# A change to a kernel

A Trainium2 kernel in Tile. Each change is traced through the code before it is run; then its result is given, and at the end why.

## The inputs

From the reference program:

~~~python
D_MODEL = 1024
BATCH = 1
SEQ = 2048
DEPTH = 1
PLE_DIM = 256
MLA_HEADS = 4
QK_NOPE_DIM = 128
QK_ROPE_DIM = 64
QK_HEAD_DIM = QK_NOPE_DIM + QK_ROPE_DIM
V_HEAD_DIM = 128
Q_LORA_RANK = 256
KV_LORA_RANK = 128
ROPE_THETA = 10000.0
MLA_WIDTH = MLA_HEADS * V_HEAD_DIM
Q_BLOCK = 128
MLSTM_HEADS = 4
MLSTM_HEAD_DIM = 128
MLSTM_WIDTH = MLSTM_HEADS * MLSTM_HEAD_DIM
CONV_WIDTH = 4
CHUNK = 64
D_MIX = MLA_WIDTH + MLSTM_WIDTH
IN_SIZES = (Q_LORA_RANK, KV_LORA_RANK, QK_ROPE_DIM, MLSTM_WIDTH, MLSTM_WIDTH, MLSTM_WIDTH, MLSTM_WIDTH, MLSTM_HEADS, MLSTM_HEADS)
D_IN = sum(IN_SIZES)
D_FF = ((8 * D_MODEL + 3 * 256 - 1) // (3 * 256)) * 256
EPS = 1e-6
kernel_name = "hymba_mla_mlstm_layer"
_drawn_inputs = setup_inputs
def setup_inputs(seed: int = 0) -> dict:
    key = jax.random.key(seed)
    ks = jax.random.split(key, 26)
    f32 = jnp.float32
    def nrm(k, shape, scale):
        return jax.random.normal(k, shape, f32) * scale
    def gain(k, shape):
        return 1.0 + 0.05 * jax.random.normal(k, shape, f32)
    L = DEPTH
    x = nrm(ks[0], (BATCH, SEQ, D_MODEL), 1.0)
    p = nrm(ks[1], (DEPTH, BATCH, SEQ, PLE_DIM), 1.0)
    offset = jax.random.randint(ks[2], (BATCH, 1), 0, 1024, dtype=jnp.int32)
    positions = (offset + jnp.arange(SEQ, dtype=jnp.int32)[None, :]).astype(jnp.int32)
    return {
        "x": x,
        "p": p,
        "positions": positions,
        "attn_pre_norm": gain(ks[3], (L, D_MODEL)),
        "attn_post_norm": gain(ks[4], (L, D_MODEL)),
        "w_in": nrm(ks[5], (L, D_MODEL, D_IN), D_MODEL ** -0.5),
        "q_norm": gain(ks[6], (L, Q_LORA_RANK)),
        "kv_norm": gain(ks[7], (L, KV_LORA_RANK)),
        "w_uq": nrm(ks[8], (L, Q_LORA_RANK, MLA_HEADS * QK_HEAD_DIM), Q_LORA_RANK ** -0.5),
        "w_ukv": nrm(ks[9], (L, KV_LORA_RANK, MLA_HEADS * (QK_NOPE_DIM + V_HEAD_DIM)), KV_LORA_RANK ** -0.5),
        "conv_w": nrm(ks[10], (L, CONV_WIDTH, 2 * MLSTM_WIDTH), CONV_WIDTH ** -0.5),
        "conv_b": nrm(ks[11], (L, 2 * MLSTM_WIDTH), 0.02),
        "gate_bias_i": nrm(ks[12], (L, MLSTM_HEADS), 0.1),
        "gate_bias_f": 3.0 + nrm(ks[13], (L, MLSTM_HEADS), 0.5),
        "mlstm_norm": gain(ks[14], (L, MLSTM_WIDTH)),
        "w_out": nrm(ks[15], (L, D_MIX, D_MODEL), D_MIX ** -0.5),
        "ffn_pre_norm": gain(ks[16], (L, D_MODEL)),
        "ffn_post_norm": gain(ks[17], (L, D_MODEL)),
        "w_gate": nrm(ks[18], (L, D_MODEL, D_FF), D_MODEL ** -0.5),
        "w_up": nrm(ks[19], (L, D_MODEL, D_FF), D_MODEL ** -0.5),
        "w_down": nrm(ks[20], (L, D_FF, D_MODEL), D_FF ** -0.5),
        "w_ple_proj": nrm(ks[21], (L, PLE_DIM, D_MODEL), PLE_DIM ** -0.5),
        "w_ple_gate": nrm(ks[22], (L, D_MODEL, D_MODEL), D_MODEL ** -0.5),
    }
def setup_inputs(seed=0):
    import zlib
    import numpy as np
    out = dict(_drawn_inputs(seed))
    spreads = {}
    factors = {'q_norm': 7.204,
     'kv_norm': 4.168,
     'conv_b': 28.607,
     'gate_bias_i': 200.0,
     'gate_bias_f': 30.832,
     'mlstm_norm': 8.0}
    for name, (base, spread) in spreads.items():
        noise = np.random.default_rng([zlib.crc32(name.encode()), seed]).standard_normal(out[name].shape)
        drawn = base * np.exp(spread * noise) if base else spread * noise
        out[name] = __import__('jax').numpy.asarray(drawn.astype(out[name].dtype))
    for name, factor in factors.items():
        out[name] = (out[name] * factor).astype(out[name].dtype)
    return out
~~~

## The kernel

This version passes the check below. Parts that the changes do not touch are left out, as marked.

~~~python
import math
from contextlib import ExitStack
import concourse.bass as bass
import concourse.tile as tile
from concourse import mybir
F32 = mybir.dt.float32
F32R = mybir.dt.float32r
I32 = mybir.dt.int32
AF = mybir.ActivationFunctionType
ALU = mybir.AluOpType
AX = mybir.AxisListType
PSUM = bass.MemoryType.PSUM
DRAM = bass.MemoryType.DRAM
P = 128
D = 1024
T = 2048
TB = 512
NB = T // TB
KD = D // P
# ... lines 20 to 22 left out
H = 4
# ... lines 24 to 29 left out
def two_pi_parts():
    import numpy as np
    from fractions import Fraction
    pi = Fraction("3.14159265358979323846264338327950288419716939937510582097494459")
    rest, parts = 2 * pi, []
    for _ in range(6):
        e = math.floor(math.log2(float(rest)))
        step = Fraction(2) ** (e - 10)
        part = (rest // step) * step
        parts.append(float(part))
        rest -= part
    return parts
# ... lines 42 to 48 stand in the diff
    def setup(self):
        nc, a = self.nc, self.a
        c = self.const = self.pool(self.ctx, "const")
        self.dram = self.pool(self.ctx, "dram", space=DRAM)
        def const(name, shape):
            t = c.tile(shape, F32, name=name)
            nc.scalar.dma_start(out=t, in_=a[name])
            return t
        self.vecs = const("vecs", [P, 48])
        self.ident = const("ident", [P, P])
        nc.vector.tensor_scalar(self.vecs[:, 8:10], self.vecs[:, 8:10], QK_SCALE, None, ALU.mult)
        self.convp = const("convp", [P, 40])
        self.ones = c.tile([P, P], F32, name="ones")
        nc.vector.memset(self.ones, 1.0)
        R = H * T // P
        self.cols = c.tile([P, 3, R], F32, name="g_cols")
        self.dec = c.tile([P, R], F32, name="g_dec")
        self.rmean = {}
        for n in (1024, 256, 128):
            self.rmean[n] = c.tile([P, 1], F32, name=f"rmean{n}")
# ... lines 69 to 75 stand in the diff
        self.so = [dt([H, P, 2 * TB], F32, name=f"so{i}") for i in range(2)]
        self.q_n = [dt([H, P, TB], F32, name=f"q_n{b}") for b in range(NB)]
        self.k_n = [dt([H, P, TB], F32, name=f"k_n{b}") for b in range(NB)]
        self.v_n = [dt([4, P, H * P], F32, name=f"v_n{b}") for b in range(NB)]
        self.q_r = [dt([2, P, TB], F32, name=f"q_r{b}") for b in range(NB)]
        self.k_r = [dt([64, TB], F32, name=f"k_r{b}") for b in range(NB)]
        self.mix = [dt([2 * H, P, TB], F32, name=f"mix{b}") for b in range(NB)]
        self.y1 = [dt([KD, P, TB], F32, name=f"y1_{b}") for b in range(NB)]
        self.h1 = [dt([KD, P, TB], F32, name=f"h1_{b}") for b in range(NB)]
# ... lines 85 to 91 stand in the diff
    def split(self, src, hi, lo, hi_eng="act", lo_eng="dve"):
        if hi_eng == "act":
            self.nc.scalar.copy(out=hi, in_=src)
        else:
            self.nc.vector.tensor_copy(out=hi, in_=src)
        self.tt(lo_eng, lo, src, hi.bitcast(F32), ALU.subtract)
    def mm3(self, out, w, x, start, stop):
        mm = self.nc.tensor.matmul
        mm(out, w[0], x[0], start=start, stop=False)
        mm(out, w[0], x[1], start=False, stop=False)
        mm(out, w[1], x[0], start=False, stop=stop)
    def rsqrt(self, pool, name, m, shape):
        v = self.nc.vector
        y = pool.tile(shape, F32, name=name + "_y", bufs=2)
        b = pool.tile(shape, F32, name=name + "_b", bufs=2)
        v.tensor_scalar(y.bitcast(I32), m.bitcast(I32), -0.5, MAGIC_RSQRT, ALU.mult, ALU.add)
        for _ in range(3):
            v.tensor_tensor(b, y, y, ALU.mult)
            v.scalar_tensor_tensor(b, b, -0.5, m, ALU.mult, ALU.mult)
            v.scalar_tensor_tensor(y, b, 1.5, y, ALU.add, ALU.mult)
        return y
    def rms_begin(self, pool, acc, n, name="nrm"):
        nc = self.nc
        st = self.aux()
        for j in range(4):
            nc.tensor.matmul(st[:, j:j + 1], acc[:, j * P:(j + 1) * P], self.rmean[n], start=True, stop=True)
# ... lines 118 to 142 stand in the diff
        return self.psx.tile([P, TB], F32, name="psx")
    def square_sum(self, acc, src, first, eng="pool"):
        nc, g = self.nc, self.g
        if first:
            nc.scalar.activation(out=acc, in_=src, func=AF.Square)
            return
        sq = g.tile([P, TB], F32, name="sq", bufs=self.sq_bufs)
        nc.scalar.activation(out=sq, in_=src, func=AF.Square)
        self.tt(eng, acc, acc, sq, ALU.add)
    def acc_tile(self):
        return self.g.tile([P, TB], F32, name="acc", bufs=self.acc_bufs)
    def load(self, src):
        t = self.g.tile([P, TB], F32, name="ld", bufs=self.ld_bufs)
        self.nc.sync.dma_start(out=t, in_=src)
        return t
    def x_pair(self, src, lo_eng="dve"):
        g = self.g
        hi = g.tile([P, TB], F32R, name="xh", bufs=28)
        lo = g.tile([P, TB], F32R, name="xl", bufs=28)
        self.split(src, hi, lo, "act", lo_eng)
        return hi, lo
    def w_pair(self, src, n=TB, lo_eng="dve"):
        g = self.g
        hi = g.tile([P, TB], F32R, name="wh", bufs=self.w_bufs)
        lo = g.tile([P, TB], F32R, name="wl", bufs=self.w_bufs)
        self.split(src[:, :n], hi[:, :n], lo[:, :n], "act", lo_eng)
        return hi, lo
    def w_load(self, src, n=TB):
        t = self.g.tile([P, TB], F32, name="wr", bufs=self.wr_bufs)
        self.nc.sync.dma_start(out=t[:, :n], in_=src)
        return t
    def x_ops(self, get):
        g, tt = self.g, self.tt
        ops = [[] for _ in range(7)]
# ... lines 177 to 184 stand in the diff
            ops[1].append(self.x_pair(t2, "pool"))
            ops[2].append(self.x_pair(b21, "pool"))
            tt("dve", b12, b22, b12, ALU.subtract)
            ops[3].append(self.x_pair(b12, "dve"))
            ops[4].append(self.x_pair(t1, "pool"))
            tt("dve", b21, t2, b21, ALU.subtract)
            ops[5].append(self.x_pair(b21, "dve"))
            ops[6].append(self.x_pair(b22, "pool"))
        return ops
    def w_ops(self, w1, w2):
        g, tt = self.g, self.tt
# ... lines 196 to 202 stand in the diff
        tt("dve", s2, s1, a11, ALU.subtract)
        o1 = self.w_pair(s2)
        o2 = self.w_pair(a12, lo_eng="pool")
        tt("pool", a21, a11, a21, ALU.subtract)
        o3 = self.w_pair(a21)
        o4 = self.w_pair(s1)
        o5 = self.w_pair(a22, lo_eng="pool")
        tt("dve", a12, a12, s2, ALU.subtract)
        o6 = self.w_pair(a12)
        return [o0, o1, o2, o3, o4, o5, o6]
    def strassen(self, xo, pairs, emit):
        nc, g, tt = self.nc, self.g, self.tt
        def ct():
            return g.tile([P, TB], F32, name="ct", bufs=self.ct_bufs)
        def prod(ps, w, x, kk, start, stop):
            s = slice(kk * P, (kk + 1) * P)
            self.mm3(ps, (w[0][:, s], w[1][:, s]), x[kk], start, stop)
        n = len(pairs)
        for j, (w1, w2) in enumerate(pairs):
            wo = self.w_ops(w1, w2)
            ps = [self.bank() for _ in range(7)]
            if j in (0, n - 1):
# ... lines 225 to 237 stand in the diff
            c1, u2, c2, u3, c5, c22 = (ct() for _ in range(6))
            nc.scalar.copy(out=c1, in_=p1)
            tt("dve", u2, p6, c1, ALU.add)
            nc.scalar.copy(out=c2, in_=p2)
            tt("pool", c1, c2, c1, ALU.add)
            emit(j, 0, 0, c1)
            tt("dve", u3, p7, u2, ALU.add)
            nc.scalar.copy(out=c5, in_=p5)
            tt("dve", c22, p5, u3, ALU.add)
            emit(j, 1, 1, c22)
            tt("dve", u3, u3, p4, ALU.subtract)
            emit(j, 1, 0, u3)
            tt("pool", u2, c5, u2, ALU.add)
            tt("dve", u2, p3, u2, ALU.add)
            emit(j, 0, 1, u2)
    def phase1(self):
        nc, a, V = self.nc, self.a, self.vecs
        st = ExitStack()
        with st:
            g = self.g = self.pool(st, "inp")
# ... lines 258 to 334 stand in the diff
                rot = []
                for i in range(2):
                    ps = self.bank()
                    for k in range(2):
# ... lines 339 to 345 stand in the diff
                    cs, sn = self.angles(b)
                    for z, (x, y, op) in enumerate(((0, 1, ALU.subtract), (1, 0, ALU.add))):
                        t1 = g.tile([P, TB], F32, name="ct", bufs=self.ct_bufs)
                        t2 = g.tile([P, TB], F32, name="ct", bufs=self.ct_bufs)
                        nc.vector.tensor_tensor(t1, rot[x], cs, ALU.mult)
                        nc.vector.tensor_tensor(t2, rot[y], sn, ALU.mult)
                        nc.gpsimd.tensor_tensor(t1, t1, t2, op)
                        nc.sync.dma_start(out=self.q_r[b][z], in_=t1)
                    self.rope_key(b, cs, sn)
    def angles(self, b):
        out = []
        for z in range(2):
            t = self.g.tile([P, TB], F32, name="ld", bufs=self.ld_bufs)
            for j in range(4):
                self.nc.sync.dma_start(out=t[32 * j:32 * j + 32, :], in_=self.cs[z, 32 * b:32 * b + 32, :])
            out.append(t)
        return out
    def rope_key(self, b, cs, sn):
        nc = self.nc
        tok = slice(b * TB, (b + 1) * TB)
        kc, ks = (self.g.tile([P, TB], F32, name="ld", bufs=self.ld_bufs) for _ in range(2))
        nc.sync.dma_start(out=kc[0:64], in_=self.kg[0:64, tok])
        nc.sync.dma_start(out=ks[0:32], in_=self.kg[32:64, tok])
        nc.sync.dma_start(out=ks[32:64], in_=self.kg[0:32, tok])
        nc.vector.tensor_tensor(kc[0:64], kc[0:64], cs[0:64], ALU.mult)
        nc.gpsimd.tensor_tensor(ks[0:64], ks[0:64], sn[0:64], ALU.mult)
# ... lines 372 to 410 stand in the diff
                    raws[i] = [g.tile([P, T2 + 3], F32, name="raw", bufs=2), 0]
                    raw = raws[i][0]
                    if tb == 0:
                        nc.gpsimd.memset(raw[:, 0:3], 0.0)
                    else:
                        nc.gpsimd.tensor_copy(out=raw[:, 0:3], in_=halo[:, i, :])
                raw = raws[i][0]
                nc.scalar.copy(out=raw[:, 3 + t * TB:3 + (t + 1) * TB], in_=c)
                raws[i][1] += 1
                if raws[i][1] == 2:
                    nc.gpsimd.tensor_copy(out=new_halo[:, i, :], in_=raw[:, T2:T2 + 3])
                    cw = self.convp[:, 5 * i:5 * i + 5]
                    for o in (0, TB):
                        cv = g.tile([P, TB], F32, name="cv", bufs=1)
                        nc.scalar.activation(out=cv, in_=raw[:, o:o + TB], func=AF.Identity,
                                             scale=cw[:, 0:1], bias=cw[:, 4:5])
                        for k in range(1, 4):
                            nc.vector.scalar_tensor_tensor(cv, raw[:, o + k:o + k + TB], cw[:, k:k + 1], cv,
                                                           ALU.mult, ALU.add)
                        nc.scalar.activation(out=cv, in_=cv, func=AF.Silu)
                        nc.sync.dma_start(out=self.qk[tb][i, :, o:o + TB], in_=cv)
            elif i < 16:
                nc.sync.dma_start(out=self.vT[tb][i - 12, :, t * TB:(t + 1) * TB], in_=c)
            else:
                h = i - 16
                nc.scalar.activation(out=c, in_=c, func=AF.Sigmoid)
                nc.gpsimd.tensor_tensor(c, c, V[:, 11 + h:12 + h].broadcast_to([P, TB]), ALU.mult)
# ... lines 438 to 487 stand in the diff
        with st:
            mp = self.mp = self.pool(st, "mlstm")
            self.psM = self.pool(st, "psM", bufs=2, space=PSUM)
            self.psO = self.pool(st, "psO", bufs=1, space=PSUM)
            self.psS = self.pool(st, "psS", bufs=3, space=PSUM)
            self.psT = self.pool(st, "psT", bufs=2, space=PSUM)
            self.Cst = mp.tile([P, H, 130], F32, name="Cst", bufs=2)
            nc.vector.memset(self.Cst, 0.0)
            self.mask2 = mp.tile([P, P], F32, name="mask2")
            nc.sync.dma_start(out=self.mask2, in_=a["mask_sl"])
            self.vaug = []
            for i in range(3):
                t = mp.tile([P, H, 130], F32, name=f"vaug{i}")
                nc.gpsimd.memset(t[:, :, 128:130], 1.0)
                self.vaug.append(t)
            self.attention(st)
    def gates(self):
# ... lines 505 to 507 left out
        R = H * NC
        def g(name, shape=(R, P)):
            return gp.tile(list(shape), F32, name="g_" + name, bufs=1)
        rows = []
        for _ in range(2):
            x = gp.tile([P, 4, P], F32, name="ct", bufs=self.ct_bufs)
# ... lines 514 to 516 left out
        self.rd = self.dram.tile([2, R, P], F32, name="g_rd")
        i16, f16 = rows[0:2]
        nc.sync.dma_start(out=i16, in_=self.kg[64:68].rearrange("h (c l) -> (h c) l", l=P))
        nc.sync.dma_start(out=f16, in_=self.kg[68:72].rearrange("h (c l) -> (h c) l", l=P))
        v.tensor_scalar(i16, i16, gb[:, 0:1], None, ALU.add)
        v.tensor_scalar(f16, f16, gb[:, 1:2], None, ALU.add)
        t, e = rows[2:4]
        v.scalar_tensor_tensor(t, f16, -1.0, f16, ALU.mult, ALU.max)
        act(out=e, in_=t, func=AF.Exp, scale=-1.0)
# ... lines 526 to 566 left out
    def mlstm(self, gi):
# ... lines 568 to 572 left out
        def bank():
            return self.psM.tile([P, TB], F32, name="ps_m")
# ... lines 575 to 582 left out
        for cc in range(2):
            c = 2 * gi + cc
            cs = slice(cc * P, (cc + 1) * P)
# ... lines 586 to 611 left out
            for hh in range(2):
                hs = (2 * hh, 2 * hh + 1)
                kv = bank().rearrange("p (a x) -> p a x", a=2)
# ... lines 615 to 642 left out
        for cc in range(2):
            cs = slice(cc * P, (cc + 1) * P)
# ... lines 645 to 649 left out
    def attention(self, st):
# ... lines 651 to 664 left out
        for h in range(H):
            self.kn, self.vn = [], []
            for qb in range(NB):
                self.kn.append(self.fetch(self.k_n[qb][h], "kn", 6))
                self.vn.append(self.fetch(self.v_n[qb][:, :, h * P:(h + 1) * P].rearrange("t p d -> p t d"), "vn", 6))
                if h == 0:
                    raw = ap.tile([P, TB], F32, name="araw", bufs=3)
                    for z in range(2):
                        nc.sync.dma_start(out=raw[64 * z:64 * z + 64], in_=self.k_r[qb])
                    hi, lo = (ap.tile([P, TB], F32R, name=f"kr{s}_{qb}") for s in range(2))
# ... lines 675 to 679 left out
    def fetch(self, src, name, bufs):
        ap = self.ap
        raw = ap.tile([P, TB], F32, name="araw", bufs=3)
# ... lines 683 to 686 left out
        hi = ap.tile([P, TB], F32R, name=name + "h", bufs=bufs)
        lo = ap.tile([P, TB], F32R, name=name + "l", bufs=bufs)
        self.split(raw, hi, lo, "act", "pool")
        return hi, lo
    def attend(self, h, qb):
# ... lines 692 to 695 left out
        raw = ap.tile([P, TB], F32, name="araw", bufs=3)
# ... lines 697 to 699 left out
        nc.scalar.copy(out=qr, in_=raw)
# ... lines 701 to 705 left out
        for j in range(4):
            qs = slice(j * P, (j + 1) * P)
            for c in range(nch):
                diag = c == qb
# ... lines 710 to 730 left out
        else:
            rs = ap.tile([P, 4], F32, name="rs", bufs=2)
# ... lines 733 to 739 left out
            v.tensor_tensor(fac, fac, rs.unsqueeze(2).broadcast_to([P, 4, nch]), ALU.mult)
        for c in range(nch):
            for j in range(4):
# ... lines 743 to 746 left out
                else:
                    nc.gpsimd.tensor_tensor(sl, sl, fac[:, j, c:c + 1].broadcast_to([P, w]), ALU.mult)
        o_ps = self.psO.tile([P, TB], F32, name="ps_o")
        nkt = 4 * qb + 4
        for kt in range(nkt):
            j0 = max(0, kt - 4 * qb)
            t_ps = self.psT.tile([P, TB], F32, name="ps_t")
            kc = slice((kt % 4) * P, (kt % 4 + 1) * P)
            for j in range(j0, 4):
                nc.tensor.transpose(t_ps[:, j * P:(j + 1) * P], pt[j, kt // 4][:, kc], self.ident)
            c0 = j0 * P
# ... lines 758 to 760 left out
            else:
                th = ap.tile([P, TB], F32R, name="pth", bufs=3)
                tl = ap.tile([P, TB], F32R, name="ptl", bufs=3)
                ph, pl = th[:, c0:], tl[:, c0:]
                a0, b0 = c0, 0
            nc.scalar.copy(out=ph[:, b0:], in_=t_ps[:, c0:])
            v.tensor_tensor(pl[:, b0:], t_ps[:, c0:], ph[:, b0:].bitcast(F32), ALU.subtract)
            vk = (vn[kt // 4][0][:, kc], vn[kt // 4][1][:, kc])
            self.mm3(o_ps[:, a0:], vk, (ph, pl), kt == 0, kt == nkt - 1)
        o = ap.tile([P, TB], F32, name="ao", bufs=2)
        nc.scalar.copy(out=o, in_=o_ps)
        nc.sync.dma_start(out=self.mix[qb][h], in_=o)
    def phase3(self):
        nc, a, V = self.nc, self.a, self.vecs
        st = ExitStack()
        with st:
            g = self.g = self.pool(st, "ffn")
# ... lines 778 to 784 stand in the diff
                for t in range(2):
                    accs[2 * tb + t] = self.acc_tile()
                seen = set()
                def emit(j, n, t, c):
                    b = 2 * tb + t
                    nc.sync.dma_start(out=dst[b][2 * j + n], in_=c)
                    self.square_sum(accs[b], c, b not in seen)
                    seen.add(b)
                self.strassen(xo, [(w[2 * j], w[2 * j + 1]) for j in range(nt // 2)], emit)
            acc1 = {}
            def first_norm(b, r):
                acc = self.acc_tile()
                for n in range(KD):
                    y = self.load(self.y1[b][n])
                    x = self.load(a["xT"][n, :, b * TB:(b + 1) * TB])
                    nc.vector.scalar_tensor_tensor(y, y, V[:, 16 + n:17 + n], r, ALU.mult, ALU.mult)
                    nc.vector.tensor_tensor(y, y, x, ALU.add)
                    nc.sync.dma_start(out=self.h1[b][n], in_=y)
                    self.square_sum(acc, y, n == 0)
                if b < 2:
                    self.later.append(lambda: rf.__setitem__(b, self.rms_begin(g, acc, 1024, f"rf{b}")))
                else:
                    self.rms_later(acc, 1024, lambda r: make_f(b, r))
            def make_f(b, r):
                for n in range(KD):
                    x = self.load(self.h1[b][n])
                    nc.vector.scalar_tensor_tensor(x, x, V[:, 24 + n:25 + n], r, ALU.mult, ALU.mult)
                    nc.sync.dma_start(out=self.f[b][n], in_=x)
                f_done.append(b)
            for tb in range(2):
                xo = self.x_ops(lambda k, t: self.load(self.mix[2 * tb + t][k]))
                linear(xo, a["w_out"], KD, tb, self.y1, acc1)
                for b in (2 * tb, 2 * tb + 1):
                    self.rms_later(acc1[b], 1024, lambda r, b=b: first_norm(b, r))
            for tb in range(2):
                def get(k, t):
                    b = 2 * tb + t
                    x = self.load(self.h1[b][k])
                    nc.vector.scalar_tensor_tensor(x, x, V[:, 24 + k:25 + k], r[t], ALU.mult, ALU.mult)
                    return x
# ... lines 825 to 833 left out
            for b in range(NB):
                xs = [self.x_pair(self.load(self.hf[b][k]), "pool" if k % 3 == 0 else "dve") for k in range(KF)]
                acc = self.acc_tile()
                for n in range(KD):
                    ps = self.bank()
# ... lines 839 to 847 left out
                    y = g.tile([P, TB], F32, name="ct", bufs=self.ct_bufs)
# ... lines 849 to 856 left out
    def second_norm(self, b, r):
        nc, V = self.nc, self.vecs
# ... lines 859 to 878 left out
    def embed(self, tb, xo):
        nc, a, g = self.nc, self.a, self.g
        pp = []
        for t in range(2):
            for k in range(2):
                x = self.load(a["pT"][k, :, (2 * tb + t) * TB:(2 * tb + t + 1) * TB])
                hi = g.tile([P, TB], F32R, name="acc", bufs=self.acc_bufs)
                lo = g.tile([P, TB], F32R, name="ppl", bufs=4)
# ... lines 887 to 889 left out
        def emit(j, n, t, c):
# ... lines 891 to 896 left out
            ps = self.aux()
# ... lines 898 to 904 left out
            else:
                hi, lo = xo[0][i] if i < 4 else xo[6 if t else 2][i - 4]
# ... lines 907 to 918 left out
def layout(inp):
# ... lines 920 to 931 left out
    kg = np.zeros((D, P), np.float32)
# ... lines 933 to 935 left out
    a["w_in"] = f(tiles(np.concatenate([w[:, 0:384], kg, mq, mk, mv, mo], axis=1)))
# ... lines 937 to 939 left out
    a["w_uq"] = f(tiles(np.concatenate(cols, axis=1)).transpose(1, 0, 2).reshape(P, 1536))
# ... lines 941 to 948 left out
    vecs = np.zeros((P, 48), np.float32)
# ... lines 950 to 958 left out
    a["ropec"] = f(np.tile(inv, 4)[:, None])
# ... lines 960 to 980 left out
~~~

## The check

Each version is built for the chip and then run in the instruction-level simulator with its race detector on. The run must end, and the outputs must be finite and agree with the reference within bounds. A version can fail by a data race, a semaphore race, a deadlock, NaN or inf, wrong values, a read of memory that it has not written, or a refusal by the build. The simulator fills memory that was never written with NaN and refuses most reads of bytes that still belong to an earlier tile. Tile gives a tile its slot at its first write; tiles of one tag take their slots in the order in which the code first writes them, while other ready work may be reordered; a deadlock over slots is found when the kernel is built. The race detector takes semaphore waits and drains, with what follows from them, as order. Queue order serves between TensorE's matmuls and transposes, except in the row-tile case below; on another engine it does not order a compute instruction's write after an earlier compute instruction's read, whatever the distance. It also counts as data races, when nothing orders them, two engines on one PSUM bank and 32-partition quadrant, reads included; two matmuls from different row tiles of one tiling mode into one bank and quadrant; and two Pool instructions in which different Q7 cores both read or both write the same 16 partitions, the cores being counted from each operand's start partition. A wait on an engine's compute instruction covers its earlier compute instructions. Most reads of SBUF or PSUM bytes last written under another tensor's name are refused, padding included.

## Change 1, to the kernel above

~~~diff
--- before.py
+++ after.py
@@ -42,7 +42,7 @@
 class Layer:
     def __init__(self, ctx, tc, a):
         self.ctx, self.tc, self.nc, self.a = ctx, tc, tc.nc, a
-        self.later = []
+        self.later, self.side = [], []
     def pool(self, stack, name, bufs=1, space=None):
         kw = {} if space is None else {"space": space}
         return stack.enter_context(self.tc.tile_pool(name=name, bufs=bufs, **kw))
@@ -69,7 +69,6 @@
             nc.vector.memset(self.rmean[n], 1.0 / n)
         dt = self.dram.tile
         self.lat_raw = [dt([3, P, TB], F32, name=f"lat_raw{b}") for b in range(NB)]
-        self.lat = [dt([3, P, TB], F32, name=f"lat{b}") for b in range(NB)]
         self.kg = dt([72, T], F32, name="kg")
         self.qk = [dt([8, P, 2 * TB], F32, name=f"qk{i}") for i in range(2)]
         self.vT = [dt([H, P, 2 * TB], F32, name=f"vT{i}") for i in range(2)]
@@ -85,7 +84,6 @@
         self.hf = [dt([KF, P, TB], F32, name=f"hf{b}") for b in range(NB)]
         self.y2 = [dt([KD, P, TB], F32, name=f"y2_{b}") for b in range(NB)]
         self.f = [dt([KD, P, TB], F32, name=f"f{b}") for b in range(NB)]
-        self.u = [dt([KD, P, TB], F32, name=f"u{b}") for b in range(2)]
         self.h2 = [dt([KD, P, TB], F32, name=f"h2_{b}") for b in range(NB)]
     def tt(self, eng, out, x, y, op):
         (self.nc.gpsimd if eng == "pool" else self.nc.vector).tensor_tensor(out=out, in0=x, in1=y, op=op)
@@ -118,25 +116,35 @@
         m = pool.tile([P, 4], F32, name=name + "_m", bufs=2)
         nc.vector.tensor_scalar(m, st[:, 0:4], EPS, None, ALU.add)
         return self.rsqrt(pool, name, m, [P, 4])
-    def rms_end(self, pool, y):
+    def rms_diag(self, pool, y):
+        dg = pool.tile([P, 4, P], F32, name="tt", bufs=self.tt_bufs)
+        self.nc.vector.tensor_tensor(dg, self.ident.unsqueeze(1).broadcast_to([P, 4, P]),
+                                     y.unsqueeze(2).broadcast_to([P, 4, P]), ALU.mult)
+        return dg
+    def rms_end(self, pool, y, dg=None):
         nc = self.nc
+        if dg is None:
+            dg = self.rms_diag(pool, y)
         rb = self.aux()
-        for j in range(4):
-            dg = pool.tile([P, P], F32, name="nrm_dg", bufs=1)
-            nc.vector.tensor_scalar(dg, self.ident, y[:, j:j + 1], None, ALU.mult)
-            nc.tensor.matmul(rb[:, j * P:(j + 1) * P], self.ones, dg, start=True, stop=True)
+        nc.tensor.matmul(rb, self.ones, dg.rearrange("p a b -> p (a b)"), start=True, stop=True)
         r = pool.tile([P, TB], F32, name="nrm_r", bufs=2)
         nc.scalar.copy(out=r, in_=rb)
         return r
     def rms_later(self, acc, n, then):
         def begin():
             y = self.rms_begin(self.g, acc, n)
-            self.later.append(lambda: then(self.rms_end(self.g, y)))
+            def diag():
+                dg = self.rms_diag(self.g, y)
+                self.later.append(lambda: then(self.rms_end(self.g, y, dg)))
+            self.later.append(diag)
         self.later.append(begin)
     def run_later(self):
         todo, self.later = self.later, []
         for f in todo:
             f()
+    def tick(self):
+        if self.side:
+            self.side.pop(0)()
     def bank(self):
         return self.ps.tile([P, TB], F32, name="ps")
     def aux(self):
@@ -177,8 +185,8 @@
         for kk in range(4):
             b11, b12 = get(kk, 0), get(kk, 1)
             b21, b22 = get(4 + kk, 0), get(4 + kk, 1)
-            t1 = g.tile([P, TB], F32, name="tt", bufs=2)
-            t2 = g.tile([P, TB], F32, name="tt", bufs=2)
+            t1 = g.tile([P, TB], F32, name="tt", bufs=self.tt_bufs)
+            t2 = g.tile([P, TB], F32, name="tt", bufs=self.tt_bufs)
             ops[0].append(self.x_pair(b11, "pool"))
             tt("dve", t1, b12, b11, ALU.subtract)
             tt("dve", t2, b22, t1, ALU.subtract)
@@ -196,7 +204,7 @@
         a11, a12 = self.w_load(w1[:, 0:512]), self.w_load(w1[:, 512:1024])
         a21, a22 = self.w_load(w2[:, 0:512]), self.w_load(w2[:, 512:1024])
         def tmp():
-            return g.tile([P, TB], F32, name="st", bufs=2)
+            return g.tile([P, TB], F32, name="tt", bufs=self.tt_bufs)
         s1, s2 = tmp(), tmp()
         tt("pool", s1, a21, a22, ALU.add)
         o0 = self.w_pair(a11, lo_eng="pool")
@@ -225,13 +233,16 @@
                 for kk in range(4):
                     for i in range(7):
                         prod(ps[i], wo[i], xo[i], kk, kk == 0, kk == 3)
-                    if kk == 1:
+                        if i in (2, 5):
+                            self.tick()
+                    if kk in (0, 2):
                         self.run_later()
             else:
                 for i in range(7):
                     for kk in range(4):
                         prod(ps[i], wo[i], xo[i], kk, kk == 0, kk == 3)
-                    if i == 3:
+                    self.tick()
+                    if i in (1, 3, 5):
                         self.run_later()
             self.run_later()
             p1, p6, p2, p7, p5, p4, p3 = ps
@@ -258,77 +269,156 @@
             self.ps = self.pool(st, "ps", bufs=7, space=PSUM)
             self.psx = self.pool(st, "psx", bufs=1, space=PSUM)
             self.ld_bufs, self.w_bufs, self.ct_bufs = 5, 7, 8
-            self.wr_bufs, self.acc_bufs, self.sq_bufs = 5, 2, 1
-            halo = None
-            rs, xo = {}, {}
-            def x_src(k, b):
-                return a["xT"][k, :, b * TB:(b + 1) * TB]
-            def stats(t, get):
-                acc = self.acc_tile()
-                for k in range(KD):
-                    self.square_sum(acc, get(k, t), k == 0, "pool" if k % 2 else "dve")
-                return acc
-            def next_u(t, r):
-                for k in range(KD):
-                    x = self.load(x_src(k, 2 + t))
-                    nc.vector.scalar_tensor_tensor(x, x, V[:, k:k + 1], r, ALU.mult, ALU.mult)
-                    nc.sync.dma_start(out=self.u[t][k], in_=x)
-            def next_stats(t):
-                acc = stats(t, lambda k, t: self.load(x_src(k, 2 + t)))
-                self.rms_later(acc, 1024, lambda r: next_u(t, r))
+            self.wr_bufs, self.acc_bufs, self.sq_bufs, self.tt_bufs = 5, 2, 1, 3
+            self.acc_l, self.y_l = {}, {}
+            x0, rs = self.lead()
             def ops(get):
                 def unit(k, t):
                     x = get(k, t)
                     nc.vector.scalar_tensor_tensor(x, x, V[:, k:k + 1], rs[t], ALU.mult, ALU.mult)
                     return x
                 return self.x_ops(unit)
-            self.rope_tables()
-            first = {}
-            def keep(k, t):
-                if (k, t) not in first:
-                    if k == 7:
-                        x = g.tile([P, TB], F32, name="ld", bufs=self.ld_bufs)
+            def next_x(k, t):
+                return self.load(a["xT"][k, :, (2 + t) * TB:(3 + t) * TB])
+            ys = {}
+            def next_stats():
+                for t in range(2):
+                    acc = self.acc_tile()
+                    for k in range(KD):
+                        self.square_sum(acc, next_x(k, t), k == 0, "pool" if k % 2 else "dve")
+                        yield
+                    self.later.append(lambda t=t, acc=acc: ys.__setitem__(t, self.rms_begin(g, acc, 1024, "ys")))
+            self.side = list(self.rope_steps())
+            halo = self.project(0, ops(lambda k, t: x0[k, t]), None, next_stats())
+            while 1 not in ys:
+                self.run_later()
+            rs = [self.rms_end(g, ys[t]) for t in range(2)]
+            self.queries(0)
+            xo = ops(next_x)
+            self.project(1, xo, halo, None)
+            self.queries(1)
+    def lead(self):
+        nc, a, g, V = self.nc, self.a, self.g, self.vecs
+        w, n = {}, 4
+        def weight(i, o):
+            raw = self.w_load(a["w_in"][i][:, o * 512:(o + 1) * 512])
+            if (i, o) == (3, 1):
+                hi, lo = (g.tile([P, TB], F32R, name="ct", bufs=self.ct_bufs) for _ in range(2))
+                self.split(raw, hi, lo, "act", "pool")
+                return hi, lo
+            return self.w_pair(raw, lo_eng="pool" if i % 2 else "dve")
+        x0, rs = {}, {}
+        for t in range(2):
+            ps = [self.bank() for _ in range(n)]
+            acc = g.tile([P, TB], F32, name="ct", bufs=self.ct_bufs)
+            for k in range(KD):
+                if k % 4 == 0:
+                    x = g.tile([P, TB], F32, name="ld", bufs=self.ld_bufs)
+                else:
+                    x = g.tile([P, TB], F32, name="xh" if k % 4 < 3 and (k != 6) else "xl", bufs=28)
+                nc.sync.dma_start(out=x, in_=a["xT"][k, :, t * TB:(t + 1) * TB])
+                x0[k, t] = x
+                hi = g.tile([P, TB], F32R, name="xh", bufs=28)
+                lo = g.tile([P, TB], F32R, name="xl", bufs=28)
+                nc.scalar.activation(out=hi, in_=x, func=AF.Copy, scale=V[:, k:k + 1])
+                nc.vector.scalar_tensor_tensor(lo, x, V[:, k:k + 1], hi.bitcast(F32), ALU.mult, ALU.subtract)
+                for i in range(n):
+                    if t == 0 and k % 4 == 0:
+                        w[i, k // 4] = weight(i, k // 4)
+                    s = slice(k % 4 * P, (k % 4 + 1) * P)
+                    wi = w[i, k // 4]
+                    self.mm3(ps[i], (wi[0][:, s], wi[1][:, s]), (hi, lo), k == 0, k == KD - 1)
+                self.square_sum(acc, x, k == 0, "pool")
+                if k == 2:
+                    self.run_later()
+            rs[t] = self.rms_end(g, self.rms_begin(g, acc, 1024))
+            for i in (2, 3, 0, 1):
+                c = g.tile([P, TB], F32, name="ct", bufs=self.ct_bufs)
+                nc.vector.tensor_tensor(c, ps[i], rs[t], ALU.mult)
+                self.latent(0, i, t, c)
+        return x0, rs
+    def latent(self, tb, i, t, c):
+        nc = self.nc
+        b = 2 * tb + t
+        if i == 3:
+            nc.sync.dma_start(out=self.kg[:, b * TB:(b + 1) * TB], in_=c[:72])
+            return
+        nc.sync.dma_start(out=self.lat_raw[b][i], in_=c)
+        kind = "kv" if i == 2 else "q"
+        first = (b, kind) not in self.acc_l
+        if first:
+            self.acc_l[b, kind] = self.acc_tile()
+        acc = self.acc_l[b, kind]
+        self.square_sum(acc, c, first)
+        if i == 2 or not first:
+            def begin():
+                self.y_l[b, kind] = self.rms_begin(self.g, acc, 128 if i == 2 else 256, "y" + kind)
+            self.later.append(begin)
+    def put(self, ps, dst, shape=None):
+        c = self.g.tile([P, TB], F32, name="ct", bufs=self.ct_bufs)
+        self.nc.scalar.copy(out=c, in_=ps)
+        self.nc.sync.dma_start(out=dst, in_=c if shape is None else c.rearrange("p (j d) -> p j d", j=shape))
+    def keys_values(self, tb):
+        nc, a, g, V = self.nc, self.a, self.g, self.vecs
+        st = {}
+        def normalise(t):
+            b = 2 * tb + t
+            if t == 0:
+                for z in range(2):
+                    st[z] = g.tile([P, 2 * TB + 3], F32R, name="raw", bufs=2)
+            x = self.load(self.lat_raw[b][2])
+            r = self.rms_end(g, self.y_l[b, "kv"])
+            nc.vector.scalar_tensor_tensor(x, x, V[:, 10:11], r, ALU.mult, ALU.mult)
+            s = slice(t * TB, (t + 1) * TB)
+            self.split(x, st[0][:, s], st[1][:, s], "act", "pool")
+        def weight(c0):
+            raw = self.w_load(a["w_ukv"][:, c0:c0 + 256], 256)
+            hi, lo = (g.tile([P, 256], F32R, name="wu" + z, bufs=1) for z in "hl")
+            self.split(raw[:, :256], hi, lo, "act", "pool")
+            st["w", c0] = hi, lo
+        def k_step(hh, i, t):
+            w = st["w", hh * 256]
+            s, x = slice(i * P, (i + 1) * P), slice(t * TB, (t + 1) * TB)
+            ps = self.aux()
+            self.mm3(ps, (w[0][:, s], w[1][:, s]), (st[0][:, x], st[1][:, x]), True, True)
+            self.put(ps, self.k_n[2 * tb + t][2 * hh + i])
+        def v_step(hh, t, jj):
+            w = st["w", 512 + hh * 256]
+            ps = self.aux()
+            for j in range(2):
+                s = slice(t * TB + (2 * jj + j) * P, t * TB + (2 * jj + j + 1) * P)
+                self.mm3(ps[:, j * 256:(j + 1) * 256], (st[0][:, s], st[1][:, s]), w, True, True)
+            dst = self.v_n[2 * tb + t][2 * jj:2 * jj + 2, :, hh * 256:(hh + 1) * 256]
+            self.put(ps, dst.rearrange("j p d -> p j d"), 2)
+        steps = [lambda: normalise(0), lambda: normalise(1)]
+        order = [c for hh in range(2) for c in (hh * 256, 512 + hh * 256)]
+        for n, c0 in enumerate(order):
+            new = []
+            hh = (c0 % 512) // 256
+            for x in range(2):
+                for y in range(2):
+                    if c0 < 512:
+                        new.append(lambda hh=hh, x=x, y=y: k_step(hh, x, y))
                     else:
-                        x = g.tile([P, TB], F32, name="xh" if k % 4 < 2 else "xl", bufs=28)
-                    nc.sync.dma_start(out=x, in_=x_src(k, t))
-                    first[k, t] = x
-                return first[k, t]
-            for k in (0, 4, 1, 5, 2, 6, 3, 7):
-                for t in range(2):
-                    keep(k, t)
-            for t in range(2):
-                rs[t] = self.rms_end(g, self.rms_begin(g, stats(t, keep), 1024))
-            xo = ops(keep)
-            halo = self.project(0, xo, None, next_stats)
-            self.up_proj(0)
-            xo = self.x_ops(lambda k, t: self.load(self.u[t][k]))
-            self.project(1, xo, halo, None)
-            self.up_proj(1)
-    def up_proj(self, tb):
-        nc, a, g = self.nc, self.a, self.g
-        lat = [[self.x_pair(self.load(self.lat[2 * tb + t][i]), "pool") for i in range(3)] for t in range(2)]
-        def put(ps, dst):
-            c = g.tile([P, TB], F32, name="ct", bufs=self.ct_bufs)
-            nc.scalar.copy(out=c, in_=ps)
-            nc.sync.dma_start(out=dst, in_=c)
-        def weight(name, c0):
-            return self.w_pair(self.w_load(a[name][:, c0:c0 + 512]), lo_eng="pool")
-        wk, wv = weight("w_ukv", 0), weight("w_ukv", 512)
+                        new.append(lambda hh=hh, x=x, y=y: v_step(hh, x, y))
+            at = len(steps) - (1 if n == 0 else 3)
+            old = steps[at]
+            steps[at] = lambda old=old, c0=c0: (old(), weight(c0))
+            steps += new
+        return steps
+    def queries(self, tb):
+        nc, a, g, V = self.nc, self.a, self.g, self.vecs
+        lat = []
         for t in range(2):
             b = 2 * tb + t
-            ckv = lat[t][2]
-            for h in range(H):
-                ps = self.bank()
-                s = slice(h * P, (h + 1) * P)
-                self.mm3(ps, (wk[0][:, s], wk[1][:, s]), ckv, True, True)
-                put(ps, self.k_n[b][h])
-            for j in range(4):
-                ps = self.bank()
-                s = slice(j * P, (j + 1) * P)
-                self.mm3(ps, (ckv[0][:, s], ckv[1][:, s]), wv, True, True)
-                put(ps, self.v_n[b][j])
+            r = self.rms_end(g, self.y_l[b, "q"])
+            lat.append([])
+            for i in range(2):
+                x = self.load(self.lat_raw[b][i])
+                nc.vector.scalar_tensor_tensor(x, x, V[:, 8 + i:9 + i], r, ALU.mult, ALU.mult)
+                lat[t].append(self.x_pair(x, "pool"))
         for i0 in (2, 0, 1):
-            w = weight("w_uq", i0 * 512)
+            w = self.w_pair(self.w_load(a["w_uq"][:, i0 * 512:(i0 + 1) * 512]), lo_eng="pool")
             for t in range(2):
                 b = 2 * tb + t
                 cq = lat[t]
@@ -339,7 +429,7 @@
                         s = slice((2 * i + k) * P, (2 * i + k + 1) * P)
                         self.mm3(ps, (w[0][:, s], w[1][:, s]), cq[k], k == 0, k == 1)
                     if i0 < 2:
-                        put(ps, self.q_n[b][2 * i0 + i])
+                        self.put(ps, self.q_n[b][2 * i0 + i])
                     else:
                         rot.append(ps)
                 if i0 == 2:
@@ -372,39 +462,26 @@
         nc.vector.tensor_tensor(kc[0:32], kc[0:32], ks[0:32], ALU.subtract)
         nc.vector.tensor_tensor(kc[32:64], kc[32:64], ks[32:64], ALU.add)
         nc.sync.dma_start(out=self.k_r[b], in_=kc[0:64])
-    def project(self, tb, xo, halo, between):
+    def project(self, tb, xo, halo, stats):
         nc, a, g, V = self.nc, self.a, self.g, self.vecs
         T2 = 2 * TB
         new_halo = g.tile([P, 8, 3], F32, name="halo", bufs=2)
-        raws, acc_q, acc_kv = {}, {}, {}
-        order = [(2, 3), (0, 1)] + [(4 + 2 * i, 5 + 2 * i) for i in range(8)]
-        def normalise(b, idx, r, g0):
-            for j, i in enumerate(idx):
-                x = self.load(self.lat_raw[b][i])
-                nc.vector.scalar_tensor_tensor(x, x, V[:, g0 + j:g0 + j + 1], r, ALU.mult, ALU.mult)
-                nc.sync.dma_start(out=self.lat[b][i], in_=x)
+        raws = {}
+        order = [(12, 13)] + [(4 + 2 * i, 5 + 2 * i) for i in range(4)] + [(14, 15), (16, 17), (18, 19)]
+        if tb == 1:
+            order = [(2, 3), (0, 1)] + order
         def emit(j, n, t, c):
             i = order[j][n]
+            at = i, t
             b = 2 * tb + t
-            if tb == 1 and (j, n, t) == (3, 0, 0):
+            if tb == 1 and at == (4, 0):
                 self.gates()
-            if between is not None and j in (5, 6) and (n, t) == (0, 0):
-                between(j - 5)
-            if i == 3:
-                nc.sync.dma_start(out=self.kg[:, b * TB:(b + 1) * TB], in_=c[:72])
-            elif i < 3:
-                nc.sync.dma_start(out=self.lat_raw[b][i], in_=c)
-                accs, last = (acc_kv, True) if i == 2 else (acc_q, t in acc_q)
-                if t not in accs:
-                    accs[t] = self.acc_tile()
-                    self.square_sum(accs[t], c, True)
-                else:
-                    self.square_sum(accs[t], c, False)
-                if last:
-                    if i == 2:
-                        self.rms_later(accs[t], 128, lambda r: normalise(b, (2,), r, 10))
-                    else:
-                        self.rms_later(accs[t], 256, lambda r: normalise(b, (0, 1), r, 8))
+            if stats is not None and (n, t) != (0, 1):
+                next(stats, None)
+            if at == (14, 0):
+                self.side += self.keys_values(tb)
+            if i < 4:
+                self.latent(tb, i, t, c)
             elif i < 12:
                 i -= 4
                 if i not in raws:
@@ -438,50 +515,62 @@
                 nc.sync.dma_start(out=self.so[tb][h, :, t * TB:(t + 1) * TB], in_=c)
         w = a["w_in"]
         self.strassen(xo, [(w[p], w[q]) for p, q in order], emit)
+        while self.side:
+            self.tick()
         return new_halo
-    def rope_tables(self):
+    def rope_steps(self):
         nc, a, g = self.nc, self.a, self.g
         v, stt, ts, tt = nc.vector, nc.vector.scalar_tensor_tensor, nc.vector.tensor_scalar, nc.vector.tensor_tensor
         c2 = two_pi_parts()
-        def tl(name, dt=F32):
-            return g.tile([P, TB], dt, name="xh", bufs=28)
-        pos = tl("pos", I32)
-        for b in range(NB):
-            nc.scalar.dma_start(out=pos[32 * b:32 * b + 32, :],
-                                in_=a["positions"][b * TB:(b + 1) * TB].partition_broadcast(32))
-        r = tl("r")
-        ropec = g.tile([P, 1], F32, name="ropec")
-        nc.scalar.dma_start(out=ropec, in_=a["ropec"])
-        v.tensor_copy(out=r, in_=pos)
-        ts(r, r, ropec[:, 0:1], None, ALU.mult)
-        k, kh, kl = tl("k"), tl("kh", F32R), tl("kl")
-        for parts in (c2, c2[:4]):
+        f = math.factorial
+        m = {}
+        self.cs = self.dram.tile([2, P, TB], F32, name="cs")
+        def load():
+            ropec = m["ropec"] = g.tile([P, 1], F32, name="ropec")
+            nc.scalar.dma_start(out=ropec, in_=a["ropec"])
+            t = [g.tile([P, 2 * TB + 3], F32, name="raw", bufs=2) for _ in range(2)]
+            r, k, kl, kh = (t[i // 2][:, i % 2 * TB:(i % 2 + 1) * TB] for i in range(4))
+            pos = k.bitcast(I32)
+            for b in range(NB):
+                nc.scalar.dma_start(out=pos[32 * b:32 * b + 32, :],
+                                    in_=a["positions"][b * TB:(b + 1) * TB].partition_broadcast(32))
+            v.tensor_copy(out=r, in_=pos)
+            ts(r, r, ropec[:, 0:1], None, ALU.mult)
+            m["t"] = r, k, kl, kh
+        def turns():
+            r, k, kl, kh = m["t"]
             ts(k, r, 1.0 / (2.0 * math.pi), MAGIC_ROUND, ALU.mult, ALU.add)
             ts(k, k, MAGIC_ROUND, None, ALU.subtract)
-            v.tensor_copy(out=kh, in_=k)
-            tt(kl, k, kh.bitcast(F32), ALU.subtract)
+            v.tensor_copy(out=kh.bitcast(F32R), in_=k)
+            tt(kl, k, kh, ALU.subtract)
+        def reduce(parts):
+            r, k, kl, kh = m["t"]
             for c in parts:
-                stt(r, kh.bitcast(F32), -c, r, ALU.mult, ALU.add)
+                stt(r, kh, -c, r, ALU.mult, ALU.add)
                 stt(r, kl, -c, r, ALU.mult, ALU.add)
-        h, z, s, co = tl("h"), tl("z"), tl("s"), tl("c")
-        ts(h, r, 0.5, None, ALU.mult)
-        tt(z, h, h, ALU.mult)
-        f = math.factorial
-        ts(s, z, 1.0 / f(13), None, ALU.mult)
-        for d, sg in ((11, -1), (9, 1), (7, -1), (5, 1), (3, -1)):
-            stt(s, s, sg / f(d), z, ALU.add, ALU.mult)
-        stt(s, s, 1.0, h, ALU.add, ALU.mult)
-        ts(co, z, 1.0 / f(12), None, ALU.mult)
-        for d, sg in ((10, -1), (8, 1), (6, -1), (4, 1), (2, -1)):
-            stt(co, co, sg / f(d), z, ALU.add, ALU.mult)
-        ts(co, co, 1.0, None, ALU.add)
-        sin, cos = k, kl
-        stt(sin, s, 2.0, co, ALU.mult, ALU.mult)
-        stt(cos, s, -2.0, s, ALU.mult, ALU.mult)
-        ts(cos, cos, 1.0, None, ALU.add)
-        self.cs = self.dram.tile([2, P, TB], F32, name="cs")
-        nc.scalar.dma_start(out=self.cs[0], in_=cos)
-        nc.scalar.dma_start(out=self.cs[1], in_=sin)
+        def square():
+            h, co, s, z = m["t"]
+            ts(h, h, 0.5, None, ALU.mult)
+            tt(z, h, h, ALU.mult)
+            ts(s, z, 1.0 / f(13), None, ALU.mult)
+            ts(co, z, 1.0 / f(12), None, ALU.mult)
+        def series(w, coefs):
+            h, co, s, z = m["t"]
+            x = co if w else s
+            for d, sg in coefs:
+                stt(x, x, sg / f(d), z, ALU.add, ALU.mult)
+        def last():
+            h, co, s, z = m["t"]
+            stt(s, s, 1.0, h, ALU.add, ALU.mult)
+            ts(co, co, 1.0, None, ALU.add)
+            stt(h, s, 2.0, co, ALU.mult, ALU.mult)
+            stt(z, s, -2.0, s, ALU.mult, ALU.mult)
+            ts(z, z, 1.0, None, ALU.add)
+            nc.scalar.dma_start(out=self.cs[0], in_=z)
+            nc.scalar.dma_start(out=self.cs[1], in_=h)
+        return [load, turns, lambda: reduce(c2[:3]), lambda: reduce(c2[3:]), turns, lambda: reduce(c2[:4]), square,
+                lambda: series(0, ((11, -1), (9, 1), (7, -1), (5, 1), (3, -1))),
+                lambda: series(1, ((10, -1), (8, 1), (6, -1), (4, 1), (2, -1))), last]
     def phase2(self):
         nc, a = self.nc, self.a
         st = ExitStack()
@@ -778,7 +867,7 @@
             self.ps = self.pool(st, "ps", bufs=7, space=PSUM)
             self.psx = self.pool(st, "psx", bufs=1, space=PSUM)
             self.ld_bufs, self.w_bufs, self.ct_bufs = 5, 7, 7
-            self.wr_bufs, self.acc_bufs, self.sq_bufs = 5, 4, 1
+            self.wr_bufs, self.acc_bufs, self.sq_bufs, self.tt_bufs = 5, 4, 1, 4
             rf, f_done = {}, []
             self.h2_done = 0
             def linear(xo, w, nt, tb, dst, accs, copy_eng="act"):
~~~

### Trace

1. The diff, hunk by hunk.
- `Layer`: adds `self.side`, a list of steps. `self.lat` and `self.u` (DRAM) go away.
- `rms_diag`/`rms_end`: one `[P,4,P]` diagonal in tag `tt` and a single 512-column matmul replace four `nrm_dg` tiles and four matmuls. The result is still `nrm_r`, `bufs=2`.
- `rms_later` gains a third stage; `tick` pops `side`.
- `x_ops`, `w_ops`: temporaries share tag `tt` (3 slots in phase 1, 4 in phase 3).
- `strassen`: `tick` and `run_later` inside the product loops.
- `phase1`: `lead`, `latent`, `put`, `keys_values` and `queries` replace the old start and `up_proj`. Tags touched: `ld` 5, `ct` 8, `xh`/`xl` 28, `wh`/`wl` 7, `acc` 2, `raw` 2, `wu*` 1, `nrm_r` 2, PSUM `psx` 1 and `ps` 7.
- `project`: new order of tiles, side work and a stats generator.
- `rope_steps`: the tables move into two `raw` tiles. Phase 3 sets `tt_bufs` to 4.

2. `rms_end`: `self.ones` is [128,128] F32, and `dg` rearranged is [128,512]. The output `rb` is [128,512] F32, which is 2048 bytes or one bank, the limit that the Trainium skill gives for one matmul (PSUM page). Column a*128+b of `rb` sums ident[p,b]*y[p,a] over p, giving y[b,a], as the four matmuls did. This closes. In `rms_begin` `st` is read into `m` before `rb` needs the single `psx` slot, so no slot is held there.

3. `lead`, tag `wh`/`wl`: eight weights, i 0..3 by two halves. (3,1) goes to `ct`, so seven pairs stay, equal to 7 slots. `ld`: k=0 and k=4 for two t make 4 of 5. `xh` raw: k=1,2,5 for two t make 6; `xl` raw: k=3,6,7 make 6; with 16 `hi` and 16 `lo` that is 22 first writes of 28. `x_ops` then needs 28 of each. For kk=0 it takes 7 and reads only the `ld` tiles (k=0,4); the `hi`/`lo` slots free as their matmuls end. kk=1 frees k=1,5, kk=2 frees k=2,6, kk=3 frees k=3,7. Before kk=3 ends, 28 pair tiles meet few held slots: `xl` holds k=3 and k=7 (4 tiles) when kk=3 begins with 21 pairs written, leaving 3 free. In kk=3 the order is `ops[0]` (b11, t=0 of k=3), `ops[1]`, `ops[2]`, then the in-place changes. b11 (3,0) is last read by `ops[0]` and t1, and b12, b21, b22 are held until their own pairs.

4. Does that last group run out? `xl` needs seven in kk=3: the first three take the free slots. The fourth is `ops[3]` on b12. b11 of k=3 lies in `xl` and is free after `ops[0]` and `t1`, so a fourth slot exists; after `ops[3]`, b12 frees a fifth; `ops[4]` takes the fifth; `ops[5]` reads b21 (k=7, t=0, in `xl`) and needs a sixth slot. `lo` of `ops[5]` is written while b21 is read, so b21 is not yet free. Held at this point: b21, b22 and 21+5 pair tiles, which is 28. The count needs rechecking against b12: the pair tiles written before `ops[5]` are `ops[0]` to `ops[4]`, five. 21+5+2 = 28, so the sixth slot would depend on some pair tile ending.

5. Continuing that question: the first product of `strassen` for j=0 runs kk outermost (`for kk in range(4)`), but the pair tiles serve all eight j, so none ends. The k=7 placement decides it: `name="xh" if k % 4 < 3 and (k != 6) else "xl"`. k=3 is 3, so `xl`; k=7 is 3, so `xl`. Hence b21 is get(7,0) and b22 is get(7,1), both `xl`. `ops[5]`'s `lo` would need slot 29 while b21 and b22 are alive. This appears to be a cycle: `lo` of (b21) waits for b21's slot, and b21 is released only after the subtraction that reads it for that `lo`. The printed loop places k=3 and k=7 there, while `ld` (`k % 4 == 0`) is spent on 0 and 4. The lines of `x_ops` between t2 and `ops[1]` are visible in the diff, and none moves b21 elsewhere. By this count the build meets a slot deadlock. It rests on the count alone, so the other tags are still followed.

6. `acc` (2) in `lead`: kv and q for t=0, released by `begin` at `if k == 2: self.run_later()` of t=1. For t=1 the two are released in `project` at kk=0. Closes.

7. j=0 ticks 8 times (4 kk by i in (2,5)), and the first two ticks of j=1 take the last two steps before its emits write `raws[0]`. The convolution pairs sit in j=1..4, and `keys_values` is appended at (14,0), j=5, and writes `st[z]` from j=6. The leftovers are drained by `while self.side`. No overlap.

8. The stats generator: three `next` per pair by eight pairs is 24, for 16 yields and the end. `ys` tiles: two of `ys_y`, 2 slots. Closes.

9. `nrm_r` (2 slots) after `project(0)`: `rs = [self.rms_end(g, ys[t]) for t in range(2)]` writes A and B. Next is `self.queries(0)`, with `r = self.rms_end(g, self.y_l[b, "q"])` for two b: C and D. Only afterwards does `xo = ops(next_x)` read A and B through `rs[t]` in `unit`. Can C get a slot? Both are held by A and B until `unit`'s multiplications have run.

10. Can those multiplications run ahead of C? They need `ld` tiles from `next_x`, first written after those of `queries(0)`: 4 latents, 2x2 from `angles`, 2x2 from `rope_key`, 12 in all, with 5 slots. The four latent loads can land, but each is released only after its multiply with C or D and its split. `angles`' first tile takes the fifth slot, and it waits on `rot`, which needs the query latents. The sixth `ld` waits for a latent, the latent for C, C for A or B, and A for `next_x` tiles that stand behind the sixth. The cycle closes on every schedule, since first writes within a tag follow code order.

11. Reads before writes: `lat_raw`, `kg` and `cs` are written by `latent` and `last` before `queries` and `rope_key` load them. `gates` at (4,0) of tb=1 comes after (2,3) has written `kg`. The `rms_end` lines name no illegal operand. `keys_values` stays within [P,256] weights and 256-column halves of one bank.

12. Weighing: the finding of steps 9 and 10 is certain, with lines `rs = [...]`, `self.queries(0)`, `ops(next_x)` and `nrm_r` `bufs=2`. Step 5's count on `xl` points to the same class. Both show when the build assigns slots, ahead of any run, race or value. Space growth is about one `tt` tile and 2 KiB of `wu`, against removed `st`, so refusal for space is not suggested. The forecast is a slot deadlock.

Verdict before the run: it deadlocks (chance of passing: 4 in 100).

### Result

The version deadlocked.

~~~text
DeadlockException: Deadlock detected!
Tile raw_1429 (needed by I-1430, InstMemset from kernel.py::491) is waiting for a slot of tag 'raw' (without tag= or offset=, a tile's tag is its name) of pool 'inp' (bufs=2); all of that tag's slots are held by raw_1227, raw_1238.
Tile xl_807 (needed by I-809, InstTensorTensor from kernel.py::89) is waiting for a slot of tag 'xl' (without tag= or offset=, a tile's tag is its name) of pool 'inp' (bufs=28); all of that tag's slots are held by xl_343, xl_596, xl_669, xl_675, xl_679, xl_684, xl_688, xl_693, xl_697, xl_707, xl_713, xl_717, xl_722, xl_726, xl_731, xl_735, xl_745, xl_751, xl_755, xl_760, xl_764, xl_769, xl_773, xl_783, xl_789, xl_793, xl_798, xl_802.
Tile ld_2633 (needed by I-2634, InstDMACopy from kernel.py::164) is waiting for a slot of tag 'ld' (without tag= or offset=, a tile's tag is its name) of pool 'inp' (bufs=5); all of that tag's slots are held by ld_2126, ld_2149, ld_2606, ld_2613, ld_2626.
Tile wr_1707 (needed by I-1708, InstDMACopy from kernel.py::180) is waiting for a slot of tag 'wr' (without tag= or offset=, a tile's tag is its name) of pool 'inp' (bufs=5); all of that tag's slots are held by wr_1484, wr_1486, wr_1488, wr_1703, wr_1705.
Tile wh_1502 (needed by I-1504, InstTensorCopy from kernel.py::92) is waiting for a slot of tag 'wh' (without tag= or offset=, a tile's tag is its name) of pool 'inp' (bufs=7); all of that tag's slots are held by wh_1100, wh_1105, wh_1314, wh_1319, wh_1498, wh_848, wh_853.
Tile ct_1634 (needed by I-1640, InstTensorCopy from kernel.py::250) is waiting for a slot of tag 'ct' (without tag= or offset=, a tile's tag is its name) of pool 'inp' (bufs=8); all of that tag's slots are held by ct_1034, ct_1036, ct_1213, ct_1215, ct_1414, ct_1415, ct_1417, ct_1419.
[cut]
~~~

## Trying a fix

Steps 4 and 5: `xl_807` is the `lo` of `ops[5]`, kept out by `xl_343` and `xl_596`, `k=7`'s raw tiles. Steps 9 and 10: `ld_2633` is likely a `queries(0)` load behind `nrm_r`. Repair: last-group inputs outside `xh`/`xl`; `rs` after `queries(0)`. The message is cut.

~~~diff
--- before.py
+++ after.py
@@ -293,6 +293,6 @@
             while 1 not in ys:
                 self.run_later()
+            self.queries(0)
             rs = [self.rms_end(g, ys[t]) for t in range(2)]
-            self.queries(0)
             xo = ops(next_x)
             self.project(1, xo, halo, None)
@@ -313,5 +313,5 @@
             acc = g.tile([P, TB], F32, name="ct", bufs=self.ct_bufs)
             for k in range(KD):
-                if k % 4 == 0:
+                if k % 4 == 3:
                     x = g.tile([P, TB], F32, name="ld", bufs=self.ld_bufs)
                 else:
~~~

Raw `k=3,7` take 4 of 5 `ld` slots. `xh` then peaks in groups 0 to 3 at about 17, 20, 23 and 28, and `xl` at 28, with no raw tile left in group 3. `queries(0)` finishes with both `nrm_r` slots before `rs` takes them. No space is added. The risk is a hidden fault in phase 3, where the third stage of `rms_later` meets left-out lines and shares `tt`; the rest of phase 1 counts out. Chance of passing: 77 in 100.

The patched version passed the check.

The `ld_2633` wait is no evidence for the second cycle: the printed part of the message names no `nrm_r` wait, and a build already stuck at `xl_807` leaves later loads waiting as well. The run confirms that the two moves together remove the slot deadlock; neither hunk was run alone, so neither is proven alone, and the patched version was not run on a chip. The patch cures the fault for the check. It gives up the start of the second block's `rms_end` ahead of `queries(0)`. Four slots for `nrm_r` would be another place to mend the second cycle only if other tags gave up the space.

## Why change 1 failed

The deciding rule is the check's: a tile takes its slot at its first write, and first writes within a tag follow code order. A write into a tag cannot use the slot of the tile that it reads, and the pair tiles serve all eight `strassen` rounds, so none of them ends early.

The passing kernel kept k=7 in `ld`, by `if k == 7`, so the last group of `x_ops` (`kk` = 3) had one raw input fewer per token block in the tags of the pairs. For `nrm_r`, the rule is that a first write into a tag whose slots are all held waits until one of the held tiles has had its last use, and that use must not itself wait for the write. There `up_proj(0)` called no `rms_end`, and the second block's factor was used up in `next_u`.

On a chip. The build stops while the instructions are being ordered, so no program exists and nothing reaches a chip.

The trace in hindsight. Steps 4 and 5 decided it by their count on `xl`, and the result settles the doubt left open in step 5. Step 12, though, ranked `nrm_r` first, while the message prints `xl` and shows no `nrm_r` wait in its uncut part. Step 11 is wrong on one harmless point: only `v_step` writes 256-column halves of a bank, while each `k_step` matmul writes all 512 columns.

The second fault, of steps 9 and 10, follows from the code and was not run on its own. The patched version mends both, so its pass does not tell them apart. No step rested on a left-out line for its finding.

To carry over. When raw tiles are parked in a tag that their own split also writes, count the slots in every group, and check that no write into that tag needs the slot of the tile it reads. Do the same for any results that hold all the slots of their tag across a call that writes that tag.
